# A change to a kernel

A Trainium2 kernel in raw Bass. Each change is traced through the code before it is run; then its result is given, and at the end why.

## The inputs

From the reference program:

~~~python
D_MODEL = 1024
BATCH = 1
SEQ = 256
DEPTH = 2
D_MIX = D_MODEL
D_FF = 2816
NSA_HEADS = 8
NSA_KV_GROUPS = 2
NSA_HEAD_DIM = 64
NSA_GROUP_SIZE = NSA_HEADS // NSA_KV_GROUPS
NSA_OUT = NSA_HEADS * NSA_HEAD_DIM
NSA_KV_DIM = NSA_KV_GROUPS * NSA_HEAD_DIM
CMP_BLOCK = 32
CMP_STRIDE = 16
SLC_BLOCK = 64
SLC_TOPK = 8
WINDOW = 512
Q_BLOCK = 128
POOL_WINDOWS = (2, 4, 8, 16)
POOL_GROUPS = 4
POOL_GROUP_DIM = 64
POOL_DIM = POOL_GROUPS * POOL_GROUP_DIM
GLA_HEADS = 4
GLA_KEY_DIM = 32
GLA_VAL_DIM = 64
GLA_GATE_RANK = 16
GLA_TAU = 16.0
GLA_CHUNK = 64
GLA_QK = GLA_HEADS * GLA_KEY_DIM
GLA_OUT = GLA_HEADS * GLA_VAL_DIM
IN_SPLITS = (NSA_OUT, NSA_KV_DIM, NSA_KV_DIM, NSA_KV_DIM, NSA_KV_DIM, NSA_KV_DIM, NSA_KV_DIM,
             3 * NSA_HEADS, POOL_DIM, GLA_QK, GLA_QK, GLA_OUT, GLA_GATE_RANK, GLA_OUT)
D_IN = NSA_OUT + 6 * NSA_KV_DIM + 3 * NSA_HEADS + POOL_DIM + 2 * GLA_QK + 2 * GLA_OUT + GLA_GATE_RANK
ALPHA = (2.0 * DEPTH) ** 0.25
LN_EPS = 1e-5
def setup_inputs(seed=0):
    out = dict(first_inputs(seed))
    for name, value in second_inputs(seed + 1).items():
        if name != "x":
            out[name + "_2"] = value
    return out
def setup_inputs(seed=0):
    import zlib
    import numpy as np
    out = dict(_drawn_inputs(seed))
    spreads = {}
    factors = {'cmp_pe': 3.684,
     'gla_ba': 3.363,
     'gla_norm_g': 3.501,
     'ada_b_2': 2.834,
     'ln_mix_b_2': 3.331,
     'ln_ffn_g_2': 8.388,
     'ln_ffn_b_2': 9.415,
     'mlstm_conv_b_2': 4.379,
     'mlstm_norm_w_2': 35.122,
     'mlstm_skip_2': 42.294,
     's5_lambda_re_2': 64.0,
     's5_lambda_im_2': 54.36,
     's5_b_re_2': 47.824,
     's5_b_im_2': 63.448,
     's5_c_re_2': 63.232,
     's5_c_im_2': 49.792,
     's5_log_dt_2': 40.752,
     's5_b_glu_2': 23.86,
     'ln_mix_g_2': 3.007}
    for name, (base, spread) in spreads.items():
        noise = np.random.default_rng([zlib.crc32(name.encode()), seed]).standard_normal(out[name].shape)
        drawn = base * np.exp(spread * noise) if base else spread * noise
        out[name] = __import__('jax').numpy.asarray(drawn.astype(out[name].dtype))
    for name, factor in factors.items():
        out[name] = (out[name] * factor).astype(out[name].dtype)
    return out
~~~

## The kernel

This version passes the check below. Parts that the changes do not touch are left out, as marked.

~~~python
from contextlib import ExitStack
import numpy as np
import concourse.bass as bass
from concourse import mybir
F32 = mybir.dt.float32
F32R = mybir.dt.float32r
U32 = mybir.dt.uint32
ALU = mybir.AluOpType
ACT = mybir.ActivationFunctionType
AX_X = mybir.AxisListType.X
P = 128
SEQ = 256
NT = SEQ // P
D = 1024
KD = D // P
DEPTH = 2
D_FF = 2816
CHUNK = 512
CHUNKS = [(c, min(CHUNK, D_FF - c)) for c in range(0, D_FF, CHUNK)]
NC = len(CHUNKS)
NG = NC * NT
FT = D_FF // P
ALPHA = (2.0 * DEPTH) ** 0.25
# ... lines 24 to 48 left out
def shape_constants():
# ... lines 50 to 53 left out
    parts["ident"] = (p == f)
    parts["ones"] = np.ones((P, P))
# ... lines 56 to 106 left out
    def after(self, name, rep=0):
# ... lines 108 to 110 left out
        self.slot, self.landed, self.over, self.before = slot, landed, over, before
class Ring:
# ... lines 113 to 123 left out
        before, self.over[slot] = self.over[slot], [over, over]
        return Panel(slot, self.landed[slot][0], over, [b for i, b in enumerate(before) if b is not None and b not in before[:i]])
    def take_place(self, place, over):
        slot, at = divmod(place, 2)
        self.landed[slot][at] += 16
        before, self.over[slot][at] = self.over[slot][at], over
# ... lines 130 to 132 left out
        self.place, self.landed, self.before = place, landed, before
TAIL = SLOTS
UP_HALVES = 4 * NC - 2
MOD_LATE = {UP_HALVES - 1: NC - 2, UP_HALVES + 1: NC - 1}
FFN_HALVES = UP_HALVES + FT // 2
# ... lines 138 to 140 left out
GATE_END = {(4 * c + 1 if c < NC - 1 else UP_HALVES - 2): c for c in range(NC)}
UP_END = {(4 * c + 3 if c < NC - 1 else UP_HALVES - 1): c for c in range(NC)}
# ... lines 143 to 146 left out
def build_program(nc, A, out, const_at, upto=None):
    stages = STAGES if upto is None else STAGES[:STAGES.index(upto) + 1]
    with ExitStack() as ctx:
        program(nc, A, out, const_at, stages, ctx)
def program(nc, A, out, const_at, stages, ctx):
    def sb(name, shape, dt=F32):
        return ctx.enter_context(nc.sbuf_tensor(name, shape, dt))
    def sem(name):
        return ctx.enter_context(nc.semaphore(name))
    psum = ctx.enter_context(nc.psum_tensor("psum", [P, 8, 512], F32))
    n_const = sum(n for _, n in const_at.values())
    consts = sb("consts", [P, n_const])
    def const(name):
        start, n = const_at[name]
        return consts[:, start:start + n]
    ident, ones = const("ident"), const("ones")
    x = sb("x", [P, NT, D])
    lnp = sb("lnp", [P, 3, D])
    bn = sb("bn", [P, NT, 2, 6])
    mv = sb("mv", [P, NT, 2])
    std = sb("std", [P, NT])
    rstd = sb("rstd", [P, NT])
    table_of = sb("table_of", [P, 1])
    eps = sb("eps", [P, 5])
    cols_a = sb("cols_a", [P, 120])
    cols_b = sb("cols_b", [P, 110])
    lam = sb("lam", [P, 96])
    pe_col = sb("pe_col", [P, DEPTH * 2, CMP_BLOCK])
    cond = sb("cond", [P, KD])
    w2bd = sb("w2bd", [P, DEPTH * 2, P])
    poolbd = sb("poolbd", [P, DEPTH * 2, P])
    gla_wa2 = sb("gla_wa2", [16, DEPTH, P])
    gla_norm = sb("gla_norm", [P, DEPTH, GLA_H * GLA_V])
# ... lines 180 to 186 stand in the diff
    token_of_slot = sb("token_of_slot", [P, 1], U32)
    x_dram = nc.dram_tensor("x_rows", [SEQ, D], F32, kind="Internal").ap()
    gate_dram = nc.dram_tensor("gate_rows", [4, D], F32, kind="Internal").ap()
    y_dram = nc.dram_tensor("y_rows", [(EXPERTS - 1) * P, D], F32, kind="Internal").ap()
    rows_clear = sb("rows_clear", [P, 1])
    row_of_token = sb("row_of_token", [P, 2, NT], U32)
    ARENA = 18480
    places = (("ring", [P, SLOTS, SLOT]), ("tail", [P, HALF]), ("xT", [P, KD, SEQ]), ("z", [P, NT, D]), ("arena", [P, ARENA]))
    with ExitStack() as named:
        ring, tail, xT, z, arena = (named.enter_context(nc.sbuf_tensor(n, shape, F32)) for n, shape in places)
    ring_r, tail_r, xT_r, z_r, arena_r = (sb(n + "_r", shape, F32R) for n, shape in places)
    class Carve:
        def __init__(self, start=0, end=ARENA, of=None):
            self.at, self.end, self.of = start, end, arena if of is None else of
        def take(self, *dims, parts=P):
            n = int(np.prod(dims))
            v = self.of[0:parts, self.at:self.at + n]
            self.at += n
            assert self.at <= self.end, (self.at, self.end)
            if len(dims) == 1:
                return v
            names = "abcd"[:len(dims)]
            return v.rearrange(f"p ({' '.join(names)}) -> p {' '.join(names)}", **dict(zip(names[1:], dims[1:])))
    cv = Carve()
    cols_a_nat = cv.take(P)
    cols_b_nat = cv.take(P)
    lam_nat = cv.take(P, parts=96)
    dt_nat = cv.take(2, parts=96)
    pe_nat = cv.take(DEPTH * 2, 2, HD, parts=CMP_BLOCK)
    ring_landed = [sem(f"ring_landed{i}") for i in range(SLOTS + 1)]
# ... lines 217 to 220 left out
    mix_params_landed, second_params_landed = sem("mix_params_landed"), sem("second_params_landed")
# ... lines 222 to 236 left out
    ada_ready, mod_done, mod_ready, gate_row_ready, gate_stored = (
        sem("ada_ready"), sem("mod_done"), sem("mod_ready"), sem("gate_row_ready"), sem("gate_stored"))
# ... lines 239 to 254 left out
    NPARAM, NMIX, NSECOND = [0], [0], [0]
# ... lines 256 to 289 left out
    def s5_pe_order():
        names = []
        for n in range(S5_UNITS + 1):
            k, odd = divmod(n, 2)
# ... lines 294 to 317 left out
    def s5_dve_order():
        names = ["angle0", "k_zero"]
        for n in range(S5_UNITS):
            k, odd = divmod(n, 2)
# ... lines 322 to 330 left out
    s5A = Events(sem("s5_act"), ["dt", "mag", "abs", "cos", "mag2"] + [f"bt{i}" for i in range(4)] + s5_act_order() +
                 ["ones", "bias", "up0", "up1", "up2", "gelu1", "xh1", "up3", "sig00", "sig01"] +
# ... lines 333 to 382 left out
    def landed_half(pn, e=None):
        slot, at = divmod(pn.place, 2)
        n = pn.landed if e is None else e * STRIDE["landed"][slot][at] + pn.landed
        return (ring_landed, half_landed)[at][slot], n
    def place(pn, of=None):
        slot, at = divmod(pn.place, 2)
# ... lines 389 to 394 left out
        for dst, src in pieces:
# ... lines 396 to 401 left out
    def rows(w):
        return w.rearrange("(k p) n -> p k n", p=P)
    cols_a_at = dict(conv_w=0, conv_b=64, norm_w=80, skip=96, s5_d=112)
    cols_b_at = dict(ada_b=0, c=96, pool_scale=104, gla_ba=108)
    def load_param(eng, sem_, count, dst, src):
        eng.dma_start(dst, src).then_inc(sem_, 16)
        count[0] += 16
    def start_sp(sp):
        sp.dma_start(ident, A["consts"][:, 0:P]).then_inc(consts_landed, 16)
        sp.dma_start(x[:, :, :], A["x"].rearrange("b (t p) d -> p (b t) d", p=P)).then_inc(x_landed, 16)
    def start_act(act):
        def load(dst, src):
            load_param(act, params_landed, NPARAM, dst, src)
        load(cols_b_nat[0:96, :], A["ada_b_2"].rearrange("l (r p) -> (l r) p", p=P))
        load(cols_b_nat[96:104, :], A["c_2"].rearrange("b (r p) -> (b r) p", p=P))
        load(cols_b_nat[104:108, :], A["pool_scale"].rearrange("l (r p) -> (l r) p", p=P))
        load(cols_b_nat[108:110, :], A["gla_ba"])
        load(cols_a_nat[0:64, :], A["mlstm_conv_w_2"].rearrange("l k (r p) -> (l k r) p", p=P))
        load(cols_a_nat[64:80, :], A["mlstm_conv_b_2"].rearrange("l (r p) -> (l r) p", p=P))
        load(cols_a_nat[80:96, :], A["mlstm_norm_w_2"].rearrange("l (r p) -> (l r) p", p=P))
        load(cols_a_nat[96:112, :], A["mlstm_skip_2"].rearrange("l (r p) -> (l r) p", p=P))
        load(cols_a_nat[112:120, :], A["s5_d_2"].rearrange("l (r p) -> (l r) p", p=P))
        load(lam_nat[0:32, :], A["s5_lambda_re_2"].rearrange("l (s g) p -> (l s) (g p)", g=2))
        load(lam_nat[32:64, :], A["s5_lambda_im_2"].rearrange("l (s g) p -> (l s) (g p)", g=2))
    def columns_sp(sp):
        def load(dst, src):
            load_param(sp, params_landed, NPARAM, dst, src)
        load(dt_nat[64:96, :], A["s5_log_dt_2"].rearrange("l (s g) -> (l s) g", g=2))
        for i in range(2):
            load(pe_nat[:, :, i, :], A["cmp_pe"].rearrange("l v j d -> j (l v) d"))
# ... lines 432 to 441 stand in the diff
            half = slice(i * HD, (i + 1) * HD)
            load(w2bd[half, :, half], A["cmp_w2"].rearrange("l v i o -> i (l v) o"))
            load(poolbd[half, :, half], A["pool_w"].rearrange("l (t h) i o -> h i (l t) o", h=2)[i])
        load(gla_wa2[:, :, :], A["gla_wa2"].rearrange("l r n -> r l n"))
        for l in range(DEPTH):
            load(gla_norm[:, l, :], A["gla_norm_g"][l].partition_broadcast(P))
    def second_params_sp(sp):
        def load(dst, src):
            load_param(sp, second_params_landed, NSECOND, dst, src)
        for i, name in enumerate(("mlstm_wq_2", "mlstm_wk_2", "mlstm_wv_2")):
            load(qkv_w[:, i, :, :], A[name][0].rearrange("(t n) i o -> (n i) t o", n=P // QKV_BLOCK))
        load(gate_w[:, :, :], rows(A["mlstm_w_gates_2"][0]))
        load(gate_b[:, :], A["mlstm_b_gates_2"][0].partition_broadcast(P))
        load(router[:, :, :], rows(A["moe_router_2"][0]))
    def columns_act(act):
        act.wait_ge(param_cols, 4)
        act.copy(cols_a[:, :], psum[:, 0, 0:120]).then_inc(param_ready, 1)
        act.copy(cols_b[:, :], psum[:, 1, 0:110]).then_inc(param_ready, 1)
        act.copy(lam[:, :], psum[:, 2, 0:96]).then_inc(param_ready, 1)
        act.copy(pe_col[:, :, :], psum[:, 3, 0:4 * CMP_BLOCK].rearrange("p (v j) -> p v j", v=4)).then_inc(param_ready, 1)
        act.wait_ge(param_ready, 4)
        act.activation(cond[:, :], cols_b[:, 96:104], ACT.Silu).then_inc(param_ready, 1)
    def start_pool(pool):
        pool.memset(w2bd[:, :, :], 0.0).then_inc(params_clear, 1)
        pool.memset(poolbd[:, :, :], 0.0).then_inc(params_clear, 1)
    def start_dve(dve):
        dve.memset(eps[:, 0:1], 4.0 * LN_EPS)
        dve.memset(eps[:, 1:2], LN_EPS)
        dve.memset(eps[:, 3:4], np.pi / 2)
        dve.memset(eps[:, 4:5], ROUND)
# ... lines 472 to 481 left out
    def columns_pe(pe):
        pe.wait_ge(params_landed, NPARAM[0])
        pe.wait_ge(param_rows, 2)
        pe.transpose(psum[:, 0, 0:120], cols_a_nat[0:120, :], ident[0:120, 0:120]).then_inc(param_cols, 1)
        pe.transpose(psum[:, 1, 0:110], cols_b_nat[0:110, :], ident[0:110, 0:110]).then_inc(param_cols, 1)
        pe.transpose(psum[:, 2, 0:96], lam_nat[:, :], ident[0:96, 0:96]).then_inc(param_cols, 1)
        for v in range(4):
            last = pe.transpose(psum[:, 3, v * CMP_BLOCK:(v + 1) * CMP_BLOCK],
                                pe_nat[:, v, :, :].rearrange("j a d -> j (a d)"), ident[0:CMP_BLOCK, 0:CMP_BLOCK])
        last.then_inc(param_cols, 1)
    def turn_x(pe, q, t):
        if q > 0:
            pe.wait_ge(x_ready, NT * (q - 1) + t + 1)
        for b in range(2):
            for k in range(4):
                last = pe.transpose(psum[:, 2 * t + b, k * P:(k + 1) * P],
                                    x[:, t, (4 * b + k) * P:(4 * b + k + 1) * P], ident)
# ... lines 499 to 506 left out
    def modulate(eng, q, i):
        l, w = divmod(q - 6, 2)
        t, b = divmod(i, 2)
        eng.wait_ge(x_turned, 4 * q + i + 1)
        for k in range(4):
            dst, src = xT[:, 4 * b + k, t * P:(t + 1) * P], psum[:, i, k * P:(k + 1) * P]
            scale, shift = (mod_col[:, l, 3 * w + v, 4 * b + k:4 * b + k + 1] for v in (1, 0))
            if eng is nc.scalar:
                last = eng.activation(dst, src, ACT.Identity, scale=scale, bias=shift)
# ... lines 516 to 518 left out
    def modulate_act(act, q, t):
        act.wait_ge(mod_ready, 24)
# ... lines 521 to 535 left out
        part = slice(t * P, (t + 1) * P)
        dve.wait_ge(xh_ready, NT * n + t + 1)
        dve.tensor_tensor(xT_r[:, :, part], xT[:, :, part], xh[:, t, :, :], ALU.subtract).then_inc(xl_ready, 2)
    def keep_busy(pe, at, times):
        for _ in range(times):
            pe.matmul(psum[:, at, :], ones, const("bands")[:, 0:512], start=True, stop=True)
    def wait_xT(pe, q):
        pe.wait_ge(xT_ready, 4 * q + 4)
    def ln_pool(pool, m):
# ... lines 545 to 553 left out
        pool.dma_start(lnp[:, 0, :], g.partition_broadcast(P)).then_inc(lnp_landed, 16)
        pool.dma_start(lnp[:, 1, :], b.partition_broadcast(P)).then_inc(lnp_landed, 16)
        if m >= 6:
            pool.wait_ge(gate_stored, 16 * 8)
            pool.dma_start(lnp[:, 2, :], gate_dram[m - 6].partition_broadcast(P)).then_inc(lnp_landed, 16)
    def lnp_count(m):
        return 16 * (2 * (m + 1) + max(0, m - 5))
    def ln_dve(dve, step, m, source, ready, between=None, measured=None, own=None):
# ... lines 562 to 565 left out
        def residual(t):
# ... lines 567 to 570 left out
            if m >= 6:
                dve.tensor_tensor(z[:, t, :], y, lnp[:, 2, :], ALU.mult).then_inc(*step.one())
# ... lines 573 to 583 left out
        def center(t):
            dve.scalar_tensor_tensor(z[:, t, :], z[:, t, :], mv[:, t, 0:1], lnp[:, 0, :], ALU.subtract,
                                     ALU.mult).then_inc(*step.one())
        def scale(t):
# ... lines 588 to 591 left out
            dve.scalar_tensor_tensor(x[:, t, :], z[:, t, :], rstd[:, t:t + 1], lnp[:, 1, :], ALU.mult,
# ... lines 593 to 604 left out
        if measured is not None:
            measured()
        dve.wait_ge(var_ready, NT * m + 2)
        center(1)
        scale(1)
    def ln_act(act, m, t):
        half = m in (0, 2, 3, 5)
        if m == 0 and t == 0:
            act.wait_ge(param_rows, 1)
        act.wait_ge(var_ready, NT * m + t + 1)
        act.activation(std[:, t:t + 1], mv[:, t, 1:2], ACT.Sqrt,
                       bias=eps[:, 0:1] if half else eps[:, 1:2]).then_inc(std_ready, 1)
    def acc(t, half=None):
        if half is None:
            return psum[:, 4 + 2 * t:6 + 2 * t, :].rearrange("p b n -> p (b n)")
        return psum[:, 4 + 2 * t + half, :]
    FFN_OF = {0: 0, 2: 1, 3: 2, 5: 3, 7: 4}
    cv = Carve(of=arena_r)
    hT = cv.take(FT, SEQ)
    hTl = cv.take(FT, SEQ)
    cv = Carve(cv.at)
    act_g = cv.take(2, CHUNK)
    h = cv.take(2, CHUNK)
    ada_acc = cv.take(CHUNK)
    ada_w = cv.take(2, KD, CHUNK // 2)
    ada_w_end = cv.at
    cv = Carve(ada_w_end - 2 * HALF)
    y_sum = cv.take(NT, D)
    y_end = cv.at
    late_gate = cv.take(NT, EXPERTS + 1)
# ... lines 635 to 641 stand in the diff
    hT_slots, hTl_slots = cv.take(FT, P), cv.take(FT, P)
    xg = cv.take(KD, P)
    xu = Carve(cv.at).take(KD, P)
    xgl = cv.take(KD, P)
    cv = Carve(cv.at)
    pick = cv.take(NT, P)
    spread = cv.take(NT, P)
    cv = Carve(cv.at, of=arena_r)
    scatter = cv.take(NT * P)
    y_part = cv.take(D)
    y_low = Carve(y_low_at, of=arena_r).take(D)
    y_rows = Carve(y_low_at).take(D)
    x_rows = Carve(y_low_at + D).take(D)
    y_scaled = x_rows
    class Pass:
        def __init__(self, key, tiles=NT, e=None):
            self.key, self.tiles, self.e = key, tiles, e
            self.n = key if isinstance(key, int) else None
            self.last = e == EXPERTS - 1 if isinstance(e, int) else False
            runs = key if e is None else e + 5
            self.halves = runs * FFN_HALVES
            self.first = key * NG if e is None else e * (NC * tiles) + 5 * NG
            self.hT, self.hTl = (hT, hTl) if tiles == NT else (hT_slots, hTl_slots)
        def next(self):
            return Pass(self.key, self.tiles, self.e + 1)
        def x_parts(self, k, t):
            if self.tiles == 1:
                return xg[:, k, :], xgl[:, k, :]
            return xh[:, t, k, :], xT_r[:, k, t * P:(t + 1) * P]
        def h_parts(self, f, t):
            return self.hT[:, f, t * P:(t + 1) * P], self.hTl[:, f, t * P:(t + 1) * P]
        def banks(self, c, t):
            b = 2 * self.tiles * ((c + 1) % 2) + 2 * t
            return psum[:, b, :], psum[:, b + 1, :]
        def groups(self, c):
            return self.first + self.tiles * (c + 1)
        def before(self, g, lag=2):
            v = self.first + (g - lag + 1)
            return v if not isinstance(v, int) or v > 0 else None
    def half_of(i):
        if i < UP_HALVES:
            c, j = divmod(i, 4)
            return ("g", c, j) if j < (2 if c < NC - 1 else 1) else ("u", c, j - (2 if c < NC - 1 else 1))
        return "d", 2 * (i - UP_HALVES), 0
    def ffn_sp(sp, key, wg, wu, wd, e=None):
        for i in range(FFN_HALVES):
            kind, c, j = half_of(i)
            if kind == "d":
                src = rows(wd)[:, c:c + 2, :]
            else:
                c0, w = CHUNKS[c]
                k = slice(j * KD // 2, (j + 1) * KD // 2) if c < NC - 1 else slice(0, KD)
                src = rows(wg if kind == "g" else wu)[:, k, c0:c0 + w]
            load_half(sp, PN[key, i], src, e)
            if (key, i) == (0, 3):
                columns_sp(sp)
            if (key, i) == (0, 5):
# ... lines 699 to 704 stand in the diff
            lhs, lhs_low = parts
            pe.matmul(dst, lhs_low, rhs, start=start, stop=False)
            pe.matmul(dst, lhs, rhs, start=False, stop=False)
            return pe.matmul(dst, lhs, rhs_low, start=False, stop=stop)
        def two(dst, parts, rhs, start):
            lhs, lhs_low = parts
            pe.matmul(dst, lhs_low, rhs, start=start, stop=False)
            return pe.matmul(dst, lhs, rhs, start=False, stop=False)
        def half_up(i):
            kind, c, j = half_of(i)
            low = place(PN[key, i], ring_r)
            w = CHUNKS[c][1]
            k0, nk = (4 * j, 4) if c < NC - 1 else (0, KD)
            is_gate = kind == "g"
            pe.wait_ge(upper_ready, r.halves + (i + 1))
            up_ = upper[i % UPPERS].rearrange("p (k n) -> p k n", n=w)
            low = low.rearrange("p (k n) -> p k n", n=w)
            if tiles == 1 and i < 2:
                dst = r.banks(c, 0)[0][:, 0:w]
                pe.wait_ge(xgh_ready, 2 * e + (i + 1))
                for k in range(nk):
                    pe.matmul(dst, r.x_parts(k0 + k, 0)[0], up_[:, k, :], start=k0 + k == 0, stop=False)
                pe.wait_ge(lower_ready, r.halves + (i + 1))
                for k in range(nk):
                    pe.matmul(dst, r.x_parts(k0 + k, 0)[0], low[:, k, :], start=False, stop=False)
                pe.wait_ge(xg_ready, 2 * e + (i + 1))
                for k in range(nk):
                    mm = pe.matmul(dst, r.x_parts(k0 + k, 0)[1], up_[:, k, :], start=False, stop=k0 + k == KD - 1)
                mm.then_inc(halves_used, 1)
                return
            for t in range(tiles):
                dst = r.banks(c, t)[0 if is_gate else 1][:, 0:w]
# ... lines 737 to 739 left out
            for t in range(tiles):
                dst = r.banks(c, t)[0 if is_gate else 1][:, 0:w]
# ... lines 742 to 744 left out
        def opening():
# ... lines 746 to 751 left out
            def products(i, t, x_part, w_parts, start=False, stop=False):
                dst = r.banks(0, t)[i // 2][:, 0:w]
# ... lines 754 to 819 left out
                pe.wait_ge(lower_ready, r.halves + (i + 1))
            else:
                pe.wait_ge(upper_ready, r.halves + (i + 1))
            up_ = upper[i % UPPERS].rearrange("p (f n) -> p f n", n=D)
            low = low.rearrange("p (f n) -> p f n", n=D)
            products = [(f, t, half) for f in (f0, f0 + 1) for t in range(tiles) for half in range(2)]
            if tiles == 1 and i == FFN_HALVES - 1:
                products.sort(key=lambda fth: fth[2])
            if tiles == NT and i == FFN_HALVES - 1:
                products.sort(key=lambda fth: fth[1])
            if not last_half:
                for f, t, half in products:
                    two(acc(t, half), r.h_parts(f, t), up_[:, f - f0, half * CHUNK:(half + 1) * CHUNK], f == 0)
                pe.wait_ge(lower_ready, r.halves + (i + 1))
                for f, t, half in products:
                    mm = pe.matmul(acc(t, half), r.h_parts(f, t)[0], low[:, f - f0, half * CHUNK:(half + 1) * CHUNK],
                                   start=False, stop=False)
                mm.then_inc(halves_used, 1)
                return
            for f, t, half in products:
                cols = slice(half * CHUNK, (half + 1) * CHUNK)
                mm = three(acc(t, half), r.h_parts(f, t), up_[:, f - f0, cols],
                           low[:, f - f0, cols], f == 0, f == FT - 1)
                if tiles == 1 and f == FT - 1 and half == 0:
                    mm.then_inc(half_done, 1)
            mm.then_inc(halves_used, 1)
        def turn(c):
            for t in range(tiles):
                g = tiles * c + t
                pe.wait_ge(h_ready, r.first + (g + 1))
                for f in range(CHUNKS[c][1] // P):
# ... lines 851 to 869 stand in the diff
                c = i // 4
                if tiles == NT and e is not None and c == 0:
                    pe.wait_ge(moe_added, e + 1)
                if c >= 2:
                    pe.wait_ge(hL_ready, r.groups(c - 2))
                    if has_mod:
                        pe.wait_ge(mod_ready, r.n * NC + c - 1)
# ... lines 877 to 884 stand in the diff
            elif r.n is not None and i >= FFN_HALVES - UPPERS:
                if i == FFN_HALVES - 1:
                    last_halves()
            else:
                (half_up if i < UP_HALVES else half_down)(i)
            if i in GATE_END and GATE_END[i] > 0 or i == UP_HALVES:
                c = GATE_END[i] - 1 if i in GATE_END else NC - 1
                turn(c)
                if has_mod and c < NC - 2:
                    mod(c)
            if has_mod and i in MOD_LATE:
                mod(MOD_LATE[i])
            if i == 3 and r.n == 0:
                columns_pe(pe)
                pe.wait_ge(param_ready, 4)
            if i == 4 * 2 + 3 and tiles == 1 and r.last:
                turn_spread(pe)
            if i == 4 * 3 + 1 and tiles == 1 and not r.last:
                index_pe(pe, e + 1)
            if i == UP_HALVES - 1 and tiles == 1:
                if not r.last:
                    turn_rows(pe, e + 1)
                pe.wait_ge(half_copied, 2 * e + 2)
        if has_mod:
            pe.wait_ge(mod_ready, (r.n + 1) * NC)
    def upper_act(act, r, i):
        act.wait_ge(*landed_half(PN[r.key, i], r.e))
        before = PN[r.key, "upper"][i // 2].before if r.e is None and i < UPPERS else []
        if before and before[0][0] is not halves_used:
            for b in before:
# ... lines 915 to 928 left out
    def ffn_act(act, r):
        tiles = r.tiles
        def silu(c):
            w = CHUNKS[c][1]
            for t in range(tiles):
# ... lines 934 to 939 left out
                act.activation(act_g[:, g % 2, 0:w], r.banks(c, t)[0][:, 0:w], ACT.Silu).then_inc(act_ready, 1)
        def copy_h(c):
            nf = CHUNKS[c][1] // P
            for t in range(tiles):
                act.wait_ge(h_turned, r.first + (tiles * c + t + 1))
                act.copy(r.hT[:, 4 * c:4 * c + nf, t * P:(t + 1) * P],
                         r.banks(c, t)[0][:, 0:nf * P].rearrange("p (f n) -> p f n", f=nf)).then_inc(hT_ready, 1)
        for i in range(FFN_HALVES):
# ... lines 948 to 960 left out
            if i == UP_HALVES + 1:
                copy_h(NC - 1)
# ... lines 963 to 968 left out
            if i in (UP_HALVES + 3, UP_HALVES + 4) and tiles == 1 and not r.last:
                gathered_act(act, r.e + 1, (i - UP_HALVES - 3,))
    def ffn_dve(dve, step, r):
        tiles = r.tiles
        def hidden(c):
# ... lines 974 to 976 left out
            for t in range(tiles):
                g = tiles * c + t
                v = r.before(g)
                if v is not None:
                    dve.wait_ge(h_turned, v)
                dve.wait_ge(act_ready, r.first + (g + 1))
                dve.tensor_tensor(h[:, g % 2, 0:w], act_g[:, g % 2, 0:w], r.banks(c, t)[1][:, 0:w], ALU.mult)\
                   .then_inc(h_ready, 1)
        def lower_h(c):
            nf = CHUNKS[c][1] // P
            for t in range(tiles):
                part = slice(4 * c, 4 * c + nf), slice(t * P, (t + 1) * P)
                dve.wait_ge(hT_ready, r.first + (tiles * c + t + 1))
                dve.tensor_tensor(r.hTl[:, part[0], part[1]],
                                  r.banks(c, t)[0][:, 0:nf * P].rearrange("p (f n) -> p f n", f=nf),
                                  r.hT[:, part[0], part[1]], ALU.subtract).then_inc(hL_ready, 1)
        has_mod = r.n is not None and r.n < 4
        for i in range(FFN_HALVES):
            if i == UP_HALVES - 1 and r.e is None:
                lower_h(NC - 2)
            if i + 2 < FFN_HALVES:
                if i > 0 or r.n is None:
                    lower_dve(dve, r, i + 2)
            elif r.e is not None and tiles == 1:
                if not r.last:
                    lower_dve(dve, r.next(), i + 2 - FFN_HALVES)
            elif r.e is not None:
                with dve.If(r.e < EXPERTS - 1):
                    lower_dve(dve, r.next(), i + 2 - FFN_HALVES)
            if i - 1 in GATE_END and GATE_END[i - 1] > 0 or i == UP_HALVES + 1:
                c = GATE_END[i - 1] - 1 if i - 1 in GATE_END else NC - 1
# ... lines 1008 to 1019 stand in the diff
                if has_mod:
                    ada(dve, step, r.n, UP_END[i], 0)
                    ada(dve, step, r.n, UP_END[i], 1)
            if r.n == 4 and "s5" in stages and UP_HALVES + 4 <= i < UP_HALVES + 8:
                s5_scale_b_dve(dve, step, i - UP_HALVES - 4)
            if i == 4 * 4 and tiles == 1 and not r.last:
                index_dve(dve, r.e + 1)
            if r.last and i == 6:
                named_dve(dve, step)
            if r.last and UP_HALVES + 2 <= i < UP_HALVES + 8:
                summed_dve(dve, i - UP_HALVES - 2)
            if i in (UP_HALVES + 2, UP_HALVES + 3) and tiles == 1 and not r.last:
                gathered_dve(dve, r.e + 1, (i - UP_HALVES - 2,))
            if i in (UP_HALVES + 5, UP_HALVES + 6) and tiles == 1 and not r.last:
                gathered_lower_dve(dve, r.e + 1, (i - UP_HALVES - 5,))
    def ada(dve, step, n, c, j):
        i = n * NC + c
        if i == 0 and j == 0:
            dve.wait_ge(param_ready, 5)
        if i > 0 and j == 0:
            dve.wait_ge(mod_done, i)
        dve.wait_ge(ada_landed[j], 16 * (i + 1))
        sums = ada_acc[:, j * (CHUNK // 2):(j + 1) * (CHUNK // 2)]
        for k in range(KD):
            src = ada_w[:, j, k, :]
            if k == 0:
                ins = dve.tensor_scalar(sums, src, cond[:, k:k + 1], None, ALU.mult)
            else:
                ins = dve.scalar_tensor_tensor(sums, src, cond[:, k:k + 1], sums, ALU.mult, ALU.add)
            if k < KD - 1:
                ins.then_inc(*step.one())
                dve.wait_ge(*step.now())
            else:
                ins.then_inc(ada_ready, 1)
    def mod_out(dve, n, c, sums):
        l, a = divmod(n * NC + c, 12)
# ... lines 1056 to 1069 stand in the diff
        for j in range(2):
            if i > 0:
                pool.wait_ge(ada_ready, 2 * i - 1 + j)
            c0 = a * CHUNK + j * (CHUNK // 2)
            pool.dma_start(ada_w[:, j, :, :], rows(A["ada_w_2"][l])[:, :, c0:c0 + CHUNK // 2]).then_inc(ada_landed[j], 16)
    def gate_pool(pool, n):
        for c in range(NC):
            i = n * NC + c
            if c == 0:
                load_ada(pool, i)
            if c < NC - 1:
                load_ada(pool, i + 1)
            l, a = divmod(i, 12)
            v, part = divmod(a, 2)
# ... lines 1084 to 1091 stand in the diff
    vv = cv.take(2, NT, P)
    gates = cv.take(NT, 3 * HEADS)
    zc = cv.take(2, 2, SEQ)
    g1 = cv.take(2, CMP_STRIDE)
    g1rep = cv.take(HEADS, CMP_STRIDE)
    kcT = cv.take(CMP_STRIDE)
    vblk = cv.take(REP, GROUPS, HD)
    u_sb = cv.take(NT, 256)
    out_at = cv.at
    gqk = cv.take(2, SEQ)
    gv = cv.take(NT, GLA_H * GLA_V)
    gaT = cv.take(SEQ)
    sr = cv.take(NT, GLA_H * GLA_V)
    gl_min, gl_abs, gl_b, gl_eb, gl_enb, gl_ekd = (cv.take(SEQ) for _ in range(6))
    gl_q, gl_k, gl_kd = (cv.take(SEQ) for _ in range(3))
    kdT = cv.take(NT, P)
    s_blk = cv.take(4, GLA_H * GLA_V)
    at_sb = cv.take(GLA_H, NT, P)
    sq = cv.take(NT, GLA_H * GLA_V)
    ss = cv.take(NT, GLA_H)
    ss_std = cv.take(NT, GLA_H)
    oC = cv.take(NT, GLA_H * GLA_V)
    pooledT = cv.take(2, SEQ)
    pT = cv.take(2, 2 * CHUNK)
    p_sb = cv.take(2, 2 * CHUNK)
    pc = cv.take(NT, HEADS, CMP_STRIDE)
    pc_max = cv.take(NT * HEADS)
    pc_sum = cv.take(NT * HEADS)
    pcT = cv.take(NT, P)
    nmax = cv.take(6, HEADS)
    rsum = cv.take(6, HEADS)
# ... lines 1123 to 1129 left out
    def out_half(l, j, of=None):
# ... lines 1131 to 1177 left out
    def mix_pe(pe, l, q):
# ... lines 1179 to 1207 left out
        def turn_p(i):
            t, b, r0, nr, nk, at = unit(i)
            pe.wait_ge(*mixV.after(f"p{i}", l))
            for g in range(GROUPS):
                for j in range(nr):
                    for kt in range(t + 1):
                        from_, to = g * CHUNK + j * nk + kt * P, kt * nr * P + j * P
                        mm = pe.transpose(bank(at + g)[:, to:to + P], p_sb[:, i % 2, from_:from_ + P], ident)
# ... lines 1216 to 1247 left out
        pe.wait_ge(mix_params_landed, NMIX[0])
# ... lines 1249 to 1266 left out
        for t in range(NT):
            mm = pe.transpose(bank(5)[:, t * P:(t + 1) * P], gl_kd[:, t * P:(t + 1) * P], ident)
# ... lines 1269 to 1280 left out
        for n, dst in enumerate((half(5, 1), half(4, 0), half(5, 0))):
# ... lines 1282 to 1314 left out
        for v in range(2):
            for j in range(CMP_BLOCK):
                late, pos = divmod(j, CMP_STRIDE)
# ... lines 1318 to 1371 left out
        for t in range(NT):
            mm = pe.transpose(bank(2)[:, t * P:(t + 1) * P], pc[:, t, :, :].rearrange("p h n -> p (h n)"), ident)
        mm.then_inc(*mixP.inc("pcT", l))
        pe.wait_ge(*mixA.after("pcT", l))
        for t in range(NT):
            for j in range(2):
                mm = pe.transpose(bank(2)[:, (2 * t + j) * P:(2 * t + j + 1) * P], oC[:, t, j * P:(j + 1) * P], ident)
# ... lines 1379 to 1392 left out
    def mix_act(act, step, l):
# ... lines 1394 to 1400 left out
        act.activation(gl_abs, gl_abs, ACT.Ln, bias=1.0).then_inc(*mixA.inc("ln1", l))
# ... lines 1402 to 1426 left out
        act.activation(ss_std[:, :, :], ss[:, :, :], ACT.Sqrt, bias=eps[:, 2:3], scale=1.0 / GLA_V)\
           .then_inc(*mixA.inc("ss_std", l))
        def exps(i):
            t, b, r0, nr, nk, at = unit(i)
            act.wait_ge(*mixV.after(f"m{i}", l))
            for g in range(GROUPS):
                for j in range(nr):
                    u = g * nr + j
                    ins = act.activation(p_sb[:, i % 2, u * nk:(u + 1) * nk], bank(at + g)[:, j * nk:(j + 1) * nk], ACT.Exp,
                                         bias=nmax[:, i, u:u + 1], accum_out=rsum[:, i, u:u + 1])
# ... lines 1437 to 1469 left out
        for i in range(2):
            ins = act.mul(xh[:, :, 4 + i, :], bank(0)[:, i * SEQ:(i + 1) * SEQ].rearrange("p (t n) -> p t n", t=NT), cols_b[:, 104 + 2 * l + i:105 + 2 * l + i])
# ... lines 1472 to 1484 left out
    def mix_dve(dve, step, l):
# ... lines 1486 to 1488 left out
        dve.wait_ge(mix_params_landed, NMIX[0])
# ... lines 1490 to 1492 left out
        dve.tensor_scalar(gl_min, bank(0)[:, SEQ:2 * SEQ], cols_b[:, 108 + l:109 + l], None, ALU.add)\
# ... lines 1494 to 1518 left out
        for n, (of, first) in enumerate(((5, SEQ), (4, 0), (5, 0))):
# ... lines 1520 to 1627 left out
        for i in range(2):
            ins = dve.scalar_tensor_tensor(xT_r[:, 4 + i, :].rearrange("p (t n) -> p t n", t=NT),
                                           bank(0)[:, i * SEQ:(i + 1) * SEQ].rearrange("p (t n) -> p t n", t=NT),
                                           cols_b[:, 104 + 2 * l + i:105 + 2 * l + i], xh[:, :, 4 + i, :], ALU.mult, ALU.subtract)
# ... lines 1632 to 1647 left out
    def mix_pool(pool, step, l):
        pool.memset(s_blk[:, :, :], 0.0)
        pool.memset(at_sb[:, :, :, :], 0.0)
        pool.wait_ge(mix_params_landed, NMIX[0])
        pool.tensor_copy(mask_r, const("causal"))
        pool.tensor_copy(ident_r, ident)
# ... lines 1654 to 1706 left out
    def ml_half(j, of=None):
# ... lines 1708 to 1734 left out
    def mlstm_pe(pe):
# ... lines 1736 to 1782 left out
        for j in range(8):
            t, c4 = divmod(j, 4)
# ... lines 1785 to 1802 left out
        pe.matmul(bank(7)[:, f0 + ML_HEADS:f0 + 2 * ML_HEADS], ones, logf[:, 0, :], start=True, stop=False)
# ... lines 1804 to 1807 left out
        for j in range(NP2):
# ... lines 1809 to 1812 left out
            if j == 5:
                pe.wait_ge(*mlV.after("diag"))
                for t, to in enumerate((4, 7)):
                    mm = pe.matmul(bank(to), ones, diag[:, t, :, :].rearrange("p h n -> p (h n)"), start=True, stop=True)
# ... lines 1817 to 1827 left out
        for t in range(NT):
# ... lines 1829 to 1831 left out
            for i in range(ML_HEADS * (t + 1)):
                mm = pe.transpose(ml_turned(t)[:, i * P:(i + 1) * P], sd[t][:, i * P:(i + 1) * P], ident)
# ... lines 1834 to 1844 left out
        def turn_h(t, i):
            pe.wait_ge(*(mlV.after(f"hn{t}") if i < 2 else mlV.after(f"hs{t}{i - 2}")))
            for c in range(4):
                ct = 4 * i + c
                mm = pe.transpose(bank(4 * t + i % 2)[:, c * P:(c + 1) * P], hn[:, t, ct * P:(ct + 1) * P], ident)
# ... lines 1850 to 1874 left out
    def mlstm_act(act, step):
# ... lines 1876 to 1882 left out
        for j in range(NP2):
# ... lines 1884 to 1888 left out
            for i in (2 * j, 2 * j + 1):
                ins = act.activation(xc[:, i, :], xc[:, i, :], ACT.Silu, bias=col_a("conv_b", i))
# ... lines 1891 to 1898 left out
        act.activation(logf[:, :, :], logf[:, :, :], ACT.Ln, bias=1.0).then_inc(*mlA.inc("ln1"))
        for j in range(NP2):
            act.copy(ml_q[:, 2 * j:2 * j + 2, :], out_of(j, f"q{j}", j)).then_inc(*mlA.inc(f"q{j}"))
        for t in range(NT):
            nk = P * (t + 1)
            act.wait_ge(*mlV.after(f"m{t}"))
            for hh in range(ML_HEADS):
                ins = act.activation(sd[t][:, hh * nk:(hh + 1) * nk], sd[t][:, hh * nk:(hh + 1) * nk], ACT.Exp,
                                     bias=ml_neg[:, t, hh:hh + 1])
# ... lines 1908 to 1916 left out
        def deviation(t):
            act.wait_ge(*mlV.after(f"mv{t}"))
            act.activation(ml_std[:, t, :], ml_v2[:, t, :], ACT.Sqrt, bias=eps[:, 1:2]).then_inc(*mlA.inc(f"hstd{t}"))
# ... lines 1920 to 1924 left out
    def mlstm_dve(dve, step):
# ... lines 1926 to 1981 left out
        def copy_v(j):
            t, c4 = divmod(j, 4)
# ... lines 1984 to 2002 left out
        for t in range(NT):
            ins = dve.tensor_tensor(diag[:, t, :, :], ident.unsqueeze(1).to_broadcast([P, ML_HEADS, P]),
# ... lines 2005 to 2030 left out
        def moments(n):
            t, hh = divmod(n, ML_HEADS)
# ... lines 2033 to 2095 left out
    b_wide, b_next = (row.rearrange("p (a s g h) -> p a s g h", a=2, s=S5_T, g=2) for row in (y_row, arena[:, y_end:y_end + HALF]))
# ... lines 2097 to 2105 left out
    def s5_load_b(pool):
        pool.wait_ge(halves_used, 4 * FFN_HALVES + UP_HALVES)
        for i, part in enumerate(("re", "im")):
            src = A[f"s5_b_{part}_2"][0].rearrange("(s g) p h -> (g p) s h", g=2)
            pool.dma_start(b_nat[:, i, :, :], src).then_inc(b_landed, 16)
    def s5_discrete_act(act):
# ... lines 2112 to 2118 left out
        act.activation(l_cos, l_cos, ACT.Sin, scale=-TURN, bias=eps[:, 3:4]).then_inc(*s5A.inc("cos"))
# ... lines 2120 to 2149 left out
    def s5_scale_b_dve(dve, step, piece):
# ... lines 2151 to 2154 left out
        later, part = divmod(piece, 2)
# ... lines 2156 to 2171 left out
    def s5_unit(n):
        k, u = divmod(n, 2)
# ... lines 2174 to 2180 left out
    def s5_sp(sp):
        sp.wait_ge(halves_used, 5 * FFN_HALVES)
        for i, part in enumerate(("re", "im")):
# ... lines 2184 to 2189 left out
        for i in range(4):
            h_, value = divmod(i, 2)
# ... lines 2192 to 2217 left out
    def s5_act(act, step):
        def angles(k):
            act.wait_ge(*s5A.after(f"rot{k - 1}" if k > 0 else "bt3"))
            for j in range(QUAD):
                turns = turn[:, QUAD * k + j:QUAD * k + j + 1]
                act.activation(phase[:, j, :], steps, ACT.Identity, scale=turns)
                ins = act.activation(whole[:, j, :], steps, ACT.Identity, scale=turns, bias=eps[:, 4:5])
            ins.then_inc(*s5A.inc(f"phase{k}"))
        def rotations(k):
# ... lines 2227 to 2234 left out
            act.activation(r[:, 0, :, :], r[:, 0, :, :], ACT.Sin, scale=-TURN, bias=eps[:, 3:4]).then_inc(*s5A.inc(f"rot{k}"))
# ... lines 2236 to 2252 left out
        def copy_b(i):
            act.wait_ge(*s5P.after(f"bt{i}"))
            half, which = divmod(i, 4)
# ... lines 2256 to 2281 left out
        act.copy(glu_ones, ones[0:1, :]).then_inc(*s5A.inc("ones"))
        act.wait_ge(bias_landed, 16)
        act.copy(bias_hi, z_row[0:1, :]).then_inc(*s5A.inc("bias"))
# ... lines 2285 to 2299 left out
        part = slice(k1 - KD // 2, k1)
# ... lines 2301 to 2320 left out
    def s5_dve(dve, step):
# ... lines 2322 to 2373 left out
        dve.wait_ge(*s5A.after("bias"))
# ... lines 2375 to 2382 left out
    def gated_dve(dve, step, h_, t):
# ... lines 2384 to 2389 left out
        link(dve.tensor_tensor(gate, gate, lnp[:, 2, cols], ALU.mult))
# ... lines 2391 to 2400 left out
    def turn_b(pe, i):
        half, which = divmod(i, 4)
        for k in range(4):
            s0 = QUAD * (4 * half + k)
            mm = pe.transpose(bank(turned_b(i))[:, k * P:(k + 1) * P],
                              (b_wide, b_next)[which // 2][:, which % 2, s0:s0 + QUAD, :, :].rearrange("p s g h -> p (s g h)"),
                              ident)
# ... lines 2408 to 2411 left out
    def s5_pe(pe):
# ... lines 2413 to 2434 left out
        def turn_c(k):
# ... lines 2436 to 2440 left out
            for i in range(2):
                mm = pe.transpose(bank(7)[:, i * P:(i + 1) * P], c_nat[:, i, k, :], ident)
# ... lines 2443 to 2453 left out
        def inputs(n):
            k, u = divmod(n, 2)
# ... lines 2456 to 2469 left out
        for n in range(S5_UNITS + 1):
            k, odd = divmod(n, 2)
# ... lines 2472 to 2490 left out
        def biased(p, t):
            h_, is_value = divmod(p, 2)
# ... lines 2493 to 2535 left out
    def route_pe(pe, q):
# ... lines 2537 to 2549 left out
        pe.matmul(bank(6)[:, EXPERTS:2 * EXPERTS], ones, r_sel[:, 0, :], start=True, stop=False)
        pe.matmul(bank(6)[:, EXPERTS:2 * EXPERTS], const("upto"), r_sel[:, 1, :], start=False, stop=True)
        for t in range(NT):
            mm = pe.matmul(bank(6)[:, 2 * EXPERTS:3 * EXPERTS], ones, r_sel[:, t, :], start=t == 0, stop=t == NT - 1)
# ... lines 2554 to 2638 left out
    def turn_rows(pe, e):
        pe.wait_ge(rows_landed, 16 * e)
        for k in range(KD):
            mm = pe.transpose(bank(6 + k // 4)[:, (k % 4) * P:(k % 4 + 1) * P], x_rows[:, k * P:(k + 1) * P], ident)
# ... lines 2643 to 2652 left out
    def gathered_dve(dve, e, parts=(0, 1), ready=None):
        dve.wait_ge(*((gathered, e + 1) if ready is None else ready))
        for part in parts:
            for k in range(4 * part, 4 * part + 4):
                ins = dve.tensor_scalar(xu[:, k, :], bank(6 + k // 4)[:, (k % 4) * P:(k % 4 + 1) * P],
                                        mod_col[:, 1, 4, k:k + 1], mod_col[:, 1, 3, k:k + 1], ALU.mult, ALU.add)
            ins.then_inc(xu_ready, 1)
    def gathered_act(act, e, parts=(0, 1)):
        for part in parts:
# ... lines 2662 to 2664 left out
        for part in parts:
# ... lines 2666 to 2668 left out
    def turn_spread(pe):
        pe.wait_ge(spread_ready, 1)
        pe.wait_ge(xg_ready, 2 * EXPERTS)
        for t in range(NT):
            mm = pe.transpose(bank(6)[:, t * P:(t + 1) * P], spread[:, t, :], ident)
# ... lines 2674 to 2685 left out
        for i, dst in enumerate((z, y_sum)):
# ... lines 2687 to 2693 left out
    def summed_dve(dve, piece):
        t, which = divmod(piece, 3)
# ... lines 2696 to 2698 left out
        elif which == 1:
            dve.wait_ge(sums_ready, 3 * t + 1)
            ins = dve.tensor_tensor(z[:, t, :], z[:, t, :], lnp[:, 2, :], ALU.mult)
# ... lines 2702 to 2742 left out
    def last_dve(dve, step):
# ... lines 2744 to 2756 left out
        def center(t):
            dve.wait_ge(var_ready, NT * 9 + t + 1)
            dve.scalar_tensor_tensor(z[:, t, :], z[:, t, :], mv[:, t, 0:1], lnp[:, 0, :], ALU.subtract, ALU.mult)\
               .then_inc(*step.one())
        def scale(t):
            dve.wait_ge(std_ready, NT * 9 + t + 1)
            link(dve.reciprocal(rstd[:, t:t + 1], std[:, t:t + 1]))
            dve.scalar_tensor_tensor(x[:, t, :], z[:, t, :], rstd[:, t:t + 1], lnp[:, 1, :], ALU.mult, ALU.add)\
               .then_inc(x_ready, 1)
        for half in range(2):
            cols = slice(half * 512, (half + 1) * 512)
            dve.wait_ge(*((half_done, EXPERTS) if half == 0 else (halves_used, (5 + EXPERTS) * FFN_HALVES)))
            dve.tensor_tensor(y_scaled[:, cols], acc(0, half), lnp[:, 2, cols], ALU.mult).then_inc(last_scaled, 1)
# ... lines 2770 to 3045 left out
INPUTS = ["x", "ln_g", "ln_b", "ffn_wg", "ffn_wu", "ffn_wd", "w_in", "w_out", "cmp_pe", "cmp_w1", "cmp_w2", "pool_w",
          "pool_scale", "gla_wa2", "gla_ba", "gla_norm_g", "c_2", "ada_w_2", "ada_b_2", "ln_mix_g_2", "ln_mix_b_2",
# ... lines 3048 to 3052 left out
    const_at, consts = shape_constants()
    arrays = {"in_" + name: np.ascontiguousarray(inputs[name]) for name in INPUTS}
    arrays["in_consts"] = consts
    A = {name[3:]: nc.dram_tensor(name, a.shape, mybir.dt.from_np(a.dtype), kind="ExternalInput").ap()
         for name, a in arrays.items()}
# ... lines 3058 to 3067 left out
~~~

## The check

Each version is built for the chip and then run in the instruction-level simulator with its race detector on. The run must end, and the outputs must be finite and agree with the reference within bounds. A version can fail by a data race, a semaphore race, a deadlock, NaN or inf, wrong values, a read of memory that it has not written, or a refusal by the build. The simulator fills memory that was never written with NaN and refuses most reads of bytes that still belong to an earlier tile.

## Change 1, to the kernel above

~~~diff
--- before.py
+++ after.py
@@ -180,7 +180,7 @@
     qkv_w = sb("qkv_w", [P, 3, ML_T, QKV_BLOCK])
     gate_w = sb("gate_w", [P, 3 * ML_T, 2 * ML_HEADS])
     gate_b = sb("gate_b", [P, 2 * ML_HEADS])
-    ada_gb = sb("ada_gb", [8, CHUNK])
+    gate_col = sb("gate_col", [P, 8, 4])
     over = sb("over", [1, 1], mybir.dt.int32)
     router = sb("router", [P, KD, EXPERTS])
     mod_col = sb("mod_col", [P, DEPTH, 6, KD])
@@ -432,10 +432,6 @@
     def mix_params_sp(sp):
         def load(dst, src):
             load_param(sp, mix_params_landed, NMIX, dst, src)
-        ada_b = A["ada_b_2"].rearrange("l (v r n) -> l v r n", v=6, n=CHUNK)
-        for l in range(DEPTH):
-            for w in range(2):
-                load(ada_gb[4 * l + 2 * w:4 * l + 2 * w + 2, :], ada_b[l, 2 + 3 * w])
         load(consts[:, P:], A["consts"][:, P:])
         sp.wait_ge(params_clear, 2)
         for i in range(2):
@@ -635,7 +631,6 @@
     expert_gate = late_gate[:, :, 1:]
     route = cv.take(NT, 128)
     y_low_at = cv.at
-    gate_row = lnp[0:1, 2, :].rearrange("p (a n) -> p a n", a=2)
     xh = z_r[:, :, :].rearrange("p t (k n) -> p t k n", k=KD)
     upper = [ring_r[:, 3, 0:HALF], ring_r[:, 3, HALF:], tail_r[:, :]]
     cv = Carve(of=arena_r)
@@ -699,6 +694,10 @@
                 mix_params_sp(sp)
             if (key, i) == (1, 5):
                 second_params_sp(sp)
+    def mod_sums(r, c):
+        if c == NC - 2:
+            return r.banks(NC - 1, 1)[1][:, CHUNK - 4:CHUNK]
+        return r.banks(c, 0)[1][:, 0:4]
     def ffn_pe(pe, r):
         key, e, tiles = r.key, r.e, r.tiles
         def three(dst, parts, rhs, rhs_low, start, stop):
@@ -851,19 +850,11 @@
                     mm = pe.transpose(r.banks(c, t)[0][:, f * P:(f + 1) * P], h[:, g % 2, f * P:(f + 1) * P], ident)
                 mm.then_inc(h_turned, 1)
         def mod(c):
-            l, a = divmod(r.n * NC + c, 12)
-            v, part = divmod(a, 2)
-            dst = r.banks(c, 0)[1]
+            dst = mod_sums(r, c)
             pe.wait_ge(ada_ready, 2 * (r.n * NC + c + 1))
-            pe.wait_ge(mix_params_landed, NMIX[0])
-            if v in (2, 5):
-                row = 4 * l + 2 * (v // 3) + part
-                pe.matmul(dst[0:1, :], ones[:, 0:1], ada_acc[:, :], start=True, stop=False)
-                pe.matmul(dst[0:1, :], ident[0:8, row:row + 1], ada_gb[:, :], start=False, stop=True).then_inc(mod_done, 1)
-            else:
-                for f in range(4):
-                    mm = pe.matmul(dst[:, f:f + 1], ada_acc[:, f * P:(f + 1) * P], ones[:, 0:1], start=True, stop=True)
-                mm.then_inc(mod_done, 1)
+            for f in range(4):
+                mm = pe.matmul(dst[:, f:f + 1], ada_acc[:, f * P:(f + 1) * P], ones[:, 0:1], start=True, stop=True)
+            mm.then_inc(mod_done, 1)
         has_mod = r.n is not None and r.n < 4
         for i in range(FFN_HALVES):
             if i < UP_HALVES and i % 4 == 0:
@@ -877,8 +868,6 @@
             if i >= UP_HALVES:
                 c = (i - UP_HALVES) // 2
                 pe.wait_ge(hL_ready, r.groups(max(c, NC - 2)) if tiles == NT and c < NC - 1 else r.groups(c))
-                if i == UP_HALVES and has_mod:
-                    pe.wait_ge(mod_ready, r.n * NC + NC - 1)
             if r.n is not None and i < 3:
                 if i == 0:
                     opening()
@@ -1008,12 +997,12 @@
                 if i != UP_HALVES - 1 or r.e is not None:
                     lower_h(c)
                 if has_mod and c < NC - 2:
-                    mod_out(dve, r.n, c, r.banks(c, 0)[1])
+                    mod_out(dve, r.n, c, mod_sums(r, c))
             if has_mod and i - 1 in MOD_LATE and MOD_LATE[i - 1] == NC - 1:
-                mod_out(dve, r.n, NC - 1, r.banks(NC - 1, 0)[1])
+                mod_out(dve, r.n, NC - 1, mod_sums(r, NC - 1))
             if i in UP_END:
                 if has_mod and i in MOD_LATE:
-                    mod_out(dve, r.n, MOD_LATE[i], r.banks(MOD_LATE[i], 0)[1])
+                    mod_out(dve, r.n, MOD_LATE[i], mod_sums(r, MOD_LATE[i]))
                 hidden(UP_END[i])
                 if i == 3 and r.n == 0:
                     columns_dve(dve)
@@ -1056,14 +1045,12 @@
         v, part = divmod(a, 2)
         i = n * NC + c
         dve.wait_ge(mod_done, i + 1)
+        bias = cols_b[:, l * 48 + a * 4:l * 48 + a * 4 + 4]
         if v in (2, 5):
             j = 2 * (2 * l + v // 3) + part
-            if j >= 2:
-                dve.wait_ge(gate_stored, 16 * (j - 1))
-            dve.tensor_scalar(gate_row[0:1, j % 2, :], sums[0:1, :], 1.0, None, ALU.add).then_inc(mod_ready, 1)
+            dve.scalar_tensor_tensor(gate_col[:, j, :], sums, 1.0, bias, ALU.add, ALU.add).then_inc(mod_ready, 1)
         else:
-            bias = cols_b[:, l * 48 + a * 4:l * 48 + a * 4 + 4]
-            dve.scalar_tensor_tensor(mod_col[:, l, v, part * 4:part * 4 + 4], sums[:, 0:4],
+            dve.scalar_tensor_tensor(mod_col[:, l, v, part * 4:part * 4 + 4], sums,
                                      1.0 if v in (1, 4) else 0.0, bias, ALU.add, ALU.add).then_inc(mod_ready, 1)
     def load_ada(pool, i):
         l, a = divmod(i, 12)
@@ -1084,8 +1071,8 @@
             if v in (2, 5):
                 j = 2 * (2 * l + v // 3) + part
                 pool.wait_ge(mod_ready, i + 1)
-                pool.dma_start(gate_dram[j // 2:j // 2 + 1, part * CHUNK:(part + 1) * CHUNK],
-                               gate_row[0:1, j % 2, :]).then_inc(gate_stored, 16)
+                pool.dma_start(gate_dram[j // 2, part * CHUNK:(part + 1) * CHUNK].rearrange("(f p) -> p f", p=P),
+                               gate_col[:, j, :], allow_slow_non_contiguous=True).then_inc(gate_stored, 16)
     cv = Carve()
     qT = cv.take(REP, SEQ)
     kT = cv.take(2, SEQ)
~~~

### Trace

1. Hunks in order.
 - `ada_gb [8, CHUNK]` becomes `gate_col [P, 8, 4]` in SBUF.
 - `mix_params_sp` loses four loads into `ada_gb`; NMIX falls by 64.
 - The alias `gate_row` over `lnp[0:1, 2, :]` goes.
 - `mod_sums(r, c)` is added: PSUM columns 508:512 of `banks(NC-1, 1)[1]` for c = NC-2, otherwise columns 0:4 of `banks(c, 0)[1]`.
 - `mod(c)` drops its row form and `pe.wait_ge(mix_params_landed, NMIX[0])`; every chunk takes four one-column matmuls.
 - `ffn_pe` drops the `mod_ready` wait at i == UP_HALVES.
 - Three `mod_out` calls pass `mod_sums`.
 - `mod_out` writes `gate_col[:, j, :]` and drops the DVE wait on `gate_stored`.
 - `gate_pool` stores `gate_col` with a strided DRAM destination.

2. Which chunks are gates? 2816 = 5*512 + 256, so NC = 6 and UP_HALVES = 22. With a = (6n + c) mod 12 and v = a//2, v is 2 or 5 only at a = 4, 5, 10, 11, meaning c = 4 and 5 of each pass. For n = 0..3, j runs 0..7 once each. `gate_col` therefore has a separate slice per gate, and no slice is rewritten. The removed DVE wait on `gate_stored` guarded reuse of two row buffers; that reuse is gone.

3. Are the gate values the same? The matmul puts the sum over `ada_acc` column f*128+p into partition p, column f. `cols_b` is the transpose of `ada_b_2` in rows of 128, 48 per layer, so `l*48 + a*4` to +4 names the same elements. Sum + 1 + bias equals the former row plus 1. The destination `"(f p) -> p f"` puts `gate_col[p, j, f]` at element f*128+p. Shapes are [128, 4] on both sides. The values agree.

4. Which banks does `mod_sums` touch? `banks(c, t)` starts at 4*((c+1)%2) + 2t. For c = 0 the start is 4, so its sums use bank 5; c = 1 gives bank 1. For c = 4, `banks(5, 1)[1]` is bank 3, and for c = 5 `banks(5, 0)[1]` is bank 1. The last chunk has w = 256, so its up product for t = 1 covers bank 3 columns 0:256; columns 508:512 are disjoint.

5. Does `start=True` in bank 3 spoil the up sum of chunk 5? `mod(4)` runs at i = 21, from `MOD_LATE`, after `half_up(21)`, the only up half of chunk 5 (it uses all KD). The Trainium skill's PSUM page says such a start clears bits and keeps data. No later matmul accumulates onto columns 0:256 before they are read, so the sum survives.

6. Can DVE read bank 3 while PE writes it? At DVE i = 21, `mod_out(..., 4, ...)` waits `mod_done` at 6n+5 and only then comes `hidden(5)`. PE's `mod(4)` is complete by then. PE next writes banks 4 to 7 in the down halves, and `turn(5)` writes banks 0 and 2 after `h_ready`. Bank 3 is quiet during both reads.

7. Was the removed `mod_ready` wait at i = 22 still needed? It kept the down product, whose `acc(0, 1)` is bank 5, off chunk 4's sums, which lay in bank 5. Those sums are now in bank 3. The other DVE readers of banks 4 to 7 are covered: `hidden(4)` by `h_ready` in `turn(4)`, and `lower_h(4)` by the kept `hL_ready` wait at `r.groups(NC - 2)`. Chunk 5: `mod(5)` at i = 23 follows `turn(5)`, which waited `h_ready`, so bank 1 has been read. The end of the pass still waits `mod_ready` at (n+1)*NC.

8. Progress: `mod(4)` needs `ada_ready` 2*(6n+5), from DVE's `ada` at i = 19; DVE's i = 21 needs `mod_done` from PE i = 21; PE's `turn(5)` at i = 22 needs `hidden(5)`. No cycle appears. Pool waits `mod_ready` i+1 as before.

9. What else did the removed wait in `mod` guard? The matmul still reads `ones[:, 0:1]` as its moving operand. `ident` is filled by `sp.dma_start(ident, A["consts"][:, 0:P]).then_inc(consts_landed, 16)`, so it occupies columns 0:P and `ones` lies at or past column P. Its printed writer is `load(consts[:, P:], A["consts"][:, P:])` in `mix_params_sp`, which signals only `mix_params_landed`. The sync engine issues that at `(key, i) == (0, 5)`, after the load of half 5.

10. First reader: pass n = 0. `GATE_END` holds i = 5 for c = 1, so PE runs `turn(0)` and `mod(0)` after `half_up(5)`. Is `ones` there?
 - `half_up(5)` waits `upper_ready` 6 for its weights, whose DMA was issued before the constants.
 - `turn(0)` waits `h_ready`, traced to `act_ready` and earlier products.
 - `mod(0)` waits `ada_ready` 2, from DVE's `ada` at i = 3, which needs `param_ready` 5 and `ada_landed`.
 - `columns_pe` at i = 3 waits `params_landed`, another semaphore.

 None of these follows from `mix_params_landed`.

11. Could queue order help? The Trainium skill's DMA page states that completion is not FIFO per issuing engine, and only the full semaphore count shows that data has landed. Here the constants are even issued after the half that PE awaits. The other printed waits on `mix_params_landed` are in `mix_pe`, `mix_dve` and `mix_pool`, after this pass's modulation. Most of lines 746 to 819 and 737 to 744 are left out; no printed line orders the pair. The race stays open.

12. Remaining: `gate_dram` reads wait `gate_stored` 16*8, which the eight stores give. The store's element-wise destination is 512 short runs, and the call passes a flag for that. `cols_b` is ready for DVE through `param_ready` 5. `gate_col` costs 128 bytes per partition where `ada_gb` took 2048, so space shrinks.

13. Ranking: the only fault found is PE reading `ones` in `mod(0)` of the first pass with no wait for the DMA that writes it. It is unordered on every schedule, so the race detector can report it whether or not the bytes arrive in time. Bytes not yet written would instead show as an unwritten read, but the load is small and PE still has earlier halves to work through, so a reported race is the likelier first failure.

Verdict before the run: it fails with a data race (chance of passing: 10 in 100).

### Result

The version failed with a data race.

~~~text
RaceCondition: Single-core race (core 0)
READ(consts) without proper synchronization with prior op WRITE(consts) that updates mix_params_landed to 16, but this READ only waited on mix_params_landed >= 0. The prior op is SDMA packets on HWDGE queue of SP (qSPDynamicHW) engines 0,1,2,3,4,5,6,7,8,9,10,11,12,13,14,15 (#11 on engine 0).
Prior Instruction I-63 :  SP DMACopy out=[dt.float32@consts_set+128:[[3456, 128], [1, 3328]]] in=[dt.float32@in_consts_set+128:[[3456, 128], [1, 3328]]] queue=qSPDynamicHW mode=Copy oob_is_err=True cce_op=AluOpType.bypass single_packet=False ant_dge_precooked=True  update:S[mix_params_landed]+=16
Current Instruction I-7577 :  PE Matmult wait:S[ada_ready]>=2 out=[dt.float32@psum_set+2560:[[4096, 128], [1, 1]]] in=[dt.float32@consts_set+128:[[3456, 128], [1, 1]], dt.float32@arena_set+13312:[[18480, 128], [1, 128]]] start_tensor_calc=True stop_tensor_calc=True tile_size=(128, 128) tile_position=(0, 0) 
~~~

## Trying a fix

Steps 9 to 11 found it. I-7577 is the first matmul of `mod(0)`: its wait is `ada_ready` >= 2, and it reads `ones` at consts column 128. I-63 writes columns 128 onward and brings `mix_params_landed` to 16. A repair must restore the full-count wait that `mod` lost.

~~~diff
--- before.py
+++ after.py
@@ -853,4 +853,5 @@
             dst = mod_sums(r, c)
             pe.wait_ge(ada_ready, 2 * (r.n * NC + c + 1))
+            pe.wait_ge(mix_params_landed, NMIX[0])
             for f in range(4):
                 mm = pe.matmul(dst[:, f:f + 1], ada_acc[:, f * P:(f + 1) * P], ones[:, 0:1], start=True, stop=True)
~~~

The eight loads left in `mix_params_sp` bring the semaphore to 128, so a wait for `NMIX[0]` includes the constants and orders every `ones` read in `mod`. The passing version held PE at the same place, and those loads wait only for Pool's two memsets, so a deadlock is unlikely. The remaining risk is a hidden fault in the strided gate store or in the bank 3 sums; both traced clean. Chance of passing: 89 in 100.

The patched version passed the check.

The run confirms the cure in the simulator, not on a chip. The wait takes in seven loads besides the constants, since all share one semaphore, and gives up PE's freedom to pass them. It takes back one part of the change, the dropped wait; the rest stays. The try's "must restore the full-count wait" is too strict: a wait for a semaphore that the constants load alone increments would also order the read. The forecast's "those loads wait only for Pool's two memsets" is false for the constants load, which stands before `sp.wait_ge(params_clear, 2)`. The gate store and the bank 3 sums were not tested alone.

## Why change 1 failed

The rule comes from the message and the Trainium skill's DMA page: a read must be ordered after the completion of the DMA that wrote its bytes, here by PE's own wait or through a chain of waits. Before the change, `pe.wait_ge(mix_params_landed, NMIX[0])` in `mod(c)` covered both `ada_gb` and `ones`; only `ada_gb` went away.

A chip could be harmed too: the transfer and PE run independently, so PE may read bytes not yet landed. How often that happens was not measured.

The trace in hindsight. The forecast was right. Steps 9 and 10 decided it: step 9 traced `ones` to the constants load and its semaphore, and step 10 showed that the printed waits before `mod(0)` do not imply it. One remark is false: step 13 calls the load small, but the message shows 3328 float32 columns on 128 partitions, about 1.7 MB; the race does not depend on it. Steps 10 and 11 rested partly on left-out lines of `opening()` and `half_up`, as step 11 says; the result settles that PE had no wait on `mix_params_landed` by then. The pass of the patched version also settles, for the simulator, the doubts of steps 4 to 8 about the moved sums and the removed `mod_ready` wait, and step 12's store.

To carry over. When a rewritten block drops a wait along with the operand it seemed to serve, list every operand that stays, here `ones`, find the semaphore that its writer increments, and check that some remaining wait, direct or through a chain, still orders the read after that write.
